# Indexer scores as paired half-array matmuls: unpadded index keys, units reordered by head pair, and the waits that follow

A Trainium2 kernel in raw Bass, reviewed for correctness before it was run.

## The reference

~~~python
import math
import jax
import jax.numpy as jnp
from jax import lax
import numpy as np
D_MODEL = 1024
BATCH = 1
SEQ = 1024
DEPTH = 2
DEC_BATCH = 1
DEC_SEQ = 32
PAST_LEN = 128
CHUNK = 64
Q_BLOCK = 128
N_GROUPS = 4
N_GROUP_HEADS = 4
GROUP_WIDTH = D_MODEL // N_GROUPS
HEAD_DIM = GROUP_WIDTH // N_GROUP_HEADS
MIX_WIDTH = N_GROUPS * GROUP_WIDTH
DIFF_DH = HEAD_DIM // 2
N_IDX_HEADS = 8
IDX_DIM = 64
TOPK_MAX = 256
T5_BUCKETS = 32
T5_MAX_DIST = 128
N_T5_HEADS = 2 * N_GROUP_HEADS
D_FF = 2816
CONV_W = 3
RMS_EPS = 1e-6
SUBLN_EPS = 1e-5
FORGET_BIAS_INIT = 3.0
PROJ_SIZES = (GROUP_WIDTH, GROUP_WIDTH, GROUP_WIDTH,
              GROUP_WIDTH, GROUP_WIDTH, GROUP_WIDTH,
              GROUP_WIDTH, GROUP_WIDTH, GROUP_WIDTH,
              N_IDX_HEADS * IDX_DIM, IDX_DIM, N_IDX_HEADS,
              GROUP_WIDTH, GROUP_WIDTH, GROUP_WIDTH,
              N_GROUP_HEADS)
PROJ_WIDTH = sum(PROJ_SIZES)
kernel_name = 'hybrid_streaming_encoder_step'
def rmsnorm(x, g, eps=RMS_EPS):
    xf = x.astype(jnp.float32)
    y = xf * lax.rsqrt(jnp.mean(xf * xf, axis=-1, keepdims=True) + eps)
    return (y * g.astype(jnp.float32)).astype(x.dtype)
def t5_bucket(rel):
    half = T5_BUCKETS // 2
    max_exact = half // 2
    base = jnp.where(rel > 0, half, 0)
    n = jnp.abs(rel)
    nf = jnp.maximum(n, 1).astype(jnp.float32)
    large = max_exact + (jnp.log(nf / max_exact) / math.log(T5_MAX_DIST / max_exact)
                         * (half - max_exact)).astype(jnp.int32)
    large = jnp.minimum(large, half - 1)
    return base + jnp.where(n < max_exact, n, large)
def split_proj(p):
    outs = []
    o = 0
    for s in PROJ_SIZES:
        outs.append(p[..., o:o + s])
        o += s
    return outs
def stack_rows(rows, i):
    return jnp.stack([r[i] for r in rows], axis=0)
def mix_block(qb, keys, lam, lam_init, subln_g, t5_table, topk):
    q_sb, q_df, q_ds, q_ix, w_ix, q_fx, c_q, pos_q = qb
    k_sb, v_sb, k_df, v_df, k_ds, v_ds, k_ix, k_fx, v_fx, c_k, pos_k = keys
    f32 = jnp.float32
    B, Tq = q_sb.shape[0], q_sb.shape[1]
    rel = pos_k[None, :] - pos_q[:, None]
    chunk_ok = (pos_k[None, :] // CHUNK) <= (pos_q[:, None] // CHUNK)
    scale = HEAD_DIM ** -0.5
    z = jnp.einsum('bqhd,bkhd->bhqk', q_sb.astype(f32), k_sb) * scale
    strict = rel < 0
    log_keep = jnp.where(strict, jax.nn.log_sigmoid(-z), 0.0)
    log_between = lax.cumsum(log_keep, axis=3, reverse=True) - log_keep
    a_sb = jnp.where(strict, jnp.exp(jax.nn.log_sigmoid(z) + log_between), 0.0)
    o_sb = jnp.einsum('bhqk,bkhd->bqhd', a_sb, v_sb)
    tab_df = t5_table[:, :N_GROUP_HEADS].astype(f32).T
    bias_df = tab_df[:, t5_bucket(rel)]
    s_df = jnp.einsum('bqhcd,bkhcd->bchqk', q_df.astype(f32), k_df) * (DIFF_DH ** -0.5) + bias_df
    p_df = jax.nn.softmax(jnp.where(chunk_ok, s_df, -jnp.inf), axis=-1)
    o_df = jnp.einsum('bhqk,bkhd->bqhd', p_df[:, 0] - lam * p_df[:, 1], v_df)
    o_df = rmsnorm(o_df, subln_g, SUBLN_EPS) * (1.0 - lam_init)
    s_ix = jax.nn.relu(jnp.einsum('bqhd,bkd->bqhk', q_ix.astype(f32), k_ix) * (IDX_DIM ** -0.5))
    score = jnp.einsum('bqh,bqhk->bqk', w_ix.astype(f32) * (N_IDX_HEADS ** -0.5), s_ix)
    score = jnp.where(chunk_ok, score, -jnp.inf)
    top_val, top_idx = lax.top_k(score, topk)
    valid = top_val > -jnp.inf
    take = jax.vmap(lambda a, i: a[i])
    k_sel = take(k_ds, top_idx)
    v_sel = take(v_ds, top_idx)
    rel_sel = pos_k[top_idx] - pos_q[None, :, None]
    tab_ds = t5_table[:, N_GROUP_HEADS:].astype(f32).T
    bias_ds = jnp.moveaxis(tab_ds[:, t5_bucket(rel_sel)], 0, 1)
    s_ds = jnp.einsum('bqhd,bqkhd->bhqk', q_ds.astype(f32), k_sel) * scale + bias_ds
    p_ds = jax.nn.softmax(jnp.where(valid[:, None], s_ds, -jnp.inf), axis=-1)
    o_ds = jnp.einsum('bhqk,bqkhd->bqhd', p_ds, v_sel)
    decay = jnp.moveaxis(c_q, -1, 1)[..., :, None] - jnp.moveaxis(c_k, -1, 1)[..., None, :]
    s_fx = jnp.einsum('bqhd,bkhd->bhqk', q_fx.astype(f32), k_fx) * scale + decay
    p_fx = jax.nn.softmax(jnp.where(rel <= 0, s_fx, -jnp.inf), axis=-1)
    o_fx = jnp.einsum('bhqk,bkhd->bqhd', p_fx, v_fx)
    return jnp.concatenate([o.reshape(B, Tq, GROUP_WIDTH) for o in (o_sb, o_df, o_ds, o_fx)], axis=-1)
def trunk_layer(x, past, lw, lam_init, t5_table):
    (g_mix, w_in, b_forget, w_out, lam_q1, lam_k1, lam_q2, lam_k2, diff_subln,
     g_ffn, w_gate, w_up, w_down, conv_w, conv_b) = lw
    (pk_sb, pv_sb, pk_df, pv_df, pk_ds, pv_ds, pk_ix, pk_fx, pv_fx, plogf, pconv) = past
    f32 = jnp.float32
    B, T, _ = x.shape
    P = pk_sb.shape[1]
    L = P + T
    topk = min(TOPK_MAX, L // 4)
    H, D = N_GROUP_HEADS, HEAD_DIM
    hn = rmsnorm(x, g_mix)
    parts = split_proj(jnp.einsum('btd,dn->btn', hn, w_in))
    hd = lambda a: a.reshape(B, T, H, D)
    q_sb, k_sb, v_sb = hd(parts[0]), hd(parts[1]), hd(parts[2])
    q_df = parts[3].reshape(B, T, H, 2, DIFF_DH)
    k_df = parts[4].reshape(B, T, H, 2, DIFF_DH)
    v_df = hd(parts[5])
    q_ds, k_ds, v_ds = hd(parts[6]), hd(parts[7]), hd(parts[8])
    q_ix = parts[9].reshape(B, T, N_IDX_HEADS, IDX_DIM)
    k_ix, w_ix = parts[10], parts[11]
    q_fx, k_fx, v_fx = hd(parts[12]), hd(parts[13]), hd(parts[14])
    logf = jax.nn.log_sigmoid(parts[15].astype(f32) + b_forget.astype(f32))
    cat = lambda old, new: jnp.concatenate([old.astype(f32), new.astype(f32)], axis=1)
    c_all = jnp.cumsum(cat(plogf, logf), axis=1)
    pos_k = jnp.arange(L, dtype=jnp.int32)
    pos_q = pos_k[P:]
    keys = (cat(pk_sb, k_sb), cat(pv_sb, v_sb), cat(pk_df, k_df), cat(pv_df, v_df),
            cat(pk_ds, k_ds), cat(pv_ds, v_ds), cat(pk_ix, k_ix), cat(pk_fx, k_fx),
            cat(pv_fx, v_fx), c_all, pos_k)
    lam = (jnp.exp(jnp.sum(lam_q1.astype(f32) * lam_k1.astype(f32)))
           - jnp.exp(jnp.sum(lam_q2.astype(f32) * lam_k2.astype(f32))) + lam_init)
    qs = (q_sb, q_df, q_ds, q_ix, w_ix, q_fx, c_all[:, P:])
    run = lambda qb: mix_block(qb, keys, lam, lam_init, diff_subln, t5_table, topk)
    if T % Q_BLOCK == 0:
        nb = T // Q_BLOCK
        blk = lambda a: jnp.moveaxis(a.reshape(B, nb, Q_BLOCK, *a.shape[2:]), 1, 0)
        out = lax.map(run, tuple(blk(a) for a in qs) + (pos_q.reshape(nb, Q_BLOCK),))
        mixed = jnp.moveaxis(out, 0, 1).reshape(B, T, MIX_WIDTH)
    else:
        mixed = run(qs + (pos_q,))
    x = x + jnp.einsum('btm,md->btd', mixed.astype(x.dtype), w_out)
    hn = rmsnorm(x, g_ffn)
    u = jnp.einsum('btd,df->btf', hn, w_gate)
    u_pad = jnp.concatenate([pconv.astype(u.dtype), u], axis=1)
    conv = conv_b
    for i in range(CONV_W):
        conv = conv + conv_w[i] * u_pad[:, i:i + T]
    hidden = jax.nn.silu(conv) * jnp.einsum('btd,df->btf', hn, w_up)
    x = x + jnp.einsum('btf,fd->btd', hidden, w_down)
    new_rows = (k_sb, v_sb, k_df, v_df, k_ds, v_ds, k_ix, k_fx, v_fx, logf, u_pad[:, T:])
    return x, new_rows
def setup_inputs(seed: int = 0) -> dict:
    key = jax.random.key(seed)
    ks = jax.random.split(key, 32)
    f32 = jnp.float32
    nrm = lambda k, shape, s=1.0: s * jax.random.normal(k, shape, f32)
    H, D = N_GROUP_HEADS, HEAD_DIM
    cshape = (DEPTH, DEC_BATCH, PAST_LEN, H, D)
    return {
        'x_prompt': nrm(ks[0], (BATCH, SEQ, D_MODEL)),
        'x_sample': nrm(ks[1], (DEC_BATCH, DEC_SEQ, D_MODEL)),
        'cache_sb_k': nrm(ks[2], cshape),
        'cache_sb_v': nrm(ks[3], cshape),
        'cache_diff_k': nrm(ks[4], (DEPTH, DEC_BATCH, PAST_LEN, H, 2, DIFF_DH)),
        'cache_diff_v': nrm(ks[5], cshape),
        'cache_dsa_k': nrm(ks[6], cshape),
        'cache_dsa_v': nrm(ks[7], cshape),
        'cache_dsa_kidx': nrm(ks[8], (DEPTH, DEC_BATCH, PAST_LEN, IDX_DIM)),
        'cache_fox_k': nrm(ks[9], cshape),
        'cache_fox_v': nrm(ks[10], cshape),
        'cache_fox_logf': jax.nn.log_sigmoid(FORGET_BIAS_INIT + nrm(ks[11], (DEPTH, DEC_BATCH, PAST_LEN, H))),
        'state_ffn_conv': nrm(ks[12], (DEPTH, DEC_BATCH, CONV_W - 1, D_FF)),
        'g_mix': 1.0 + nrm(ks[13], (DEPTH, D_MODEL), 0.02),
        'w_in': nrm(ks[14], (DEPTH, D_MODEL, PROJ_WIDTH), D_MODEL ** -0.5),
        'b_forget': FORGET_BIAS_INIT + nrm(ks[15], (DEPTH, H), 0.1),
        'w_out': nrm(ks[16], (DEPTH, MIX_WIDTH, D_MODEL), MIX_WIDTH ** -0.5),
        'lam_q1': nrm(ks[17], (DEPTH, DIFF_DH), 0.1),
        'lam_k1': nrm(ks[18], (DEPTH, DIFF_DH), 0.1),
        'lam_q2': nrm(ks[19], (DEPTH, DIFF_DH), 0.1),
        'lam_k2': nrm(ks[20], (DEPTH, DIFF_DH), 0.1),
        'diff_subln': 1.0 + nrm(ks[21], (DEPTH, HEAD_DIM), 0.02),
        'g_ffn': 1.0 + nrm(ks[22], (DEPTH, D_MODEL), 0.02),
        'w_gate': nrm(ks[23], (DEPTH, D_MODEL, D_FF), D_MODEL ** -0.5),
        'w_up': nrm(ks[24], (DEPTH, D_MODEL, D_FF), D_MODEL ** -0.5),
        'w_down': nrm(ks[25], (DEPTH, D_FF, D_MODEL), D_FF ** -0.5),
        'conv_w': nrm(ks[26], (DEPTH, CONV_W, D_FF), CONV_W ** -0.5),
        'conv_b': nrm(ks[27], (DEPTH, D_FF), 0.01),
        't5_table': nrm(ks[28], (T5_BUCKETS, N_T5_HEADS), 0.5),
        'g_final': 1.0 + nrm(ks[29], (D_MODEL,), 0.02),
    }
def reference(x_prompt, x_sample, cache_sb_k, cache_sb_v, cache_diff_k, cache_diff_v,
              cache_dsa_k, cache_dsa_v, cache_dsa_kidx, cache_fox_k, cache_fox_v, cache_fox_logf,
              state_ffn_conv, g_mix, w_in, b_forget, w_out, lam_q1, lam_k1, lam_q2, lam_k2,
              diff_subln, g_ffn, w_gate, w_up, w_down, conv_w, conv_b, t5_table, g_final):
    H, D = N_GROUP_HEADS, HEAD_DIM
    Bp = x_prompt.shape[0]
    dt = x_prompt.dtype
    empty_past = (jnp.zeros((Bp, 0, H, D), dt), jnp.zeros((Bp, 0, H, D), dt),
                  jnp.zeros((Bp, 0, H, 2, DIFF_DH), dt), jnp.zeros((Bp, 0, H, D), dt),
                  jnp.zeros((Bp, 0, H, D), dt), jnp.zeros((Bp, 0, H, D), dt),
                  jnp.zeros((Bp, 0, IDX_DIM), dt), jnp.zeros((Bp, 0, H, D), dt),
                  jnp.zeros((Bp, 0, H, D), dt), jnp.zeros((Bp, 0, H), jnp.float32),
                  jnp.zeros((Bp, CONV_W - 1, D_FF), dt))
    xp, xs = x_prompt, x_sample
    p_rows = []
    s_rows = []
    for l in range(DEPTH):
        lw = (g_mix[l], w_in[l], b_forget[l], w_out[l], lam_q1[l], lam_k1[l], lam_q2[l], lam_k2[l],
              diff_subln[l], g_ffn[l], w_gate[l], w_up[l], w_down[l], conv_w[l], conv_b[l])
        lam_init = 0.8 - 0.6 * math.exp(-0.3 * l)
        xp, rp = trunk_layer(xp, empty_past, lw, lam_init, t5_table)
        s_past = (cache_sb_k[l], cache_sb_v[l], cache_diff_k[l], cache_diff_v[l],
                  cache_dsa_k[l], cache_dsa_v[l], cache_dsa_kidx[l], cache_fox_k[l],
                  cache_fox_v[l], cache_fox_logf[l], state_ffn_conv[l])
        xs, rs = trunk_layer(xs, s_past, lw, lam_init, t5_table)
        p_rows.append(rp)
        s_rows.append(rs)
    y_prompt = rmsnorm(xp, g_final)
    y_sample = rmsnorm(xs, g_final)
    return (y_prompt, y_sample,
            stack_rows(p_rows, 0), stack_rows(p_rows, 1), stack_rows(p_rows, 2), stack_rows(p_rows, 3),
            stack_rows(p_rows, 4), stack_rows(p_rows, 5), stack_rows(p_rows, 6), stack_rows(p_rows, 7),
            stack_rows(p_rows, 8), stack_rows(p_rows, 9), stack_rows(p_rows, 10),
            stack_rows(s_rows, 0), stack_rows(s_rows, 1), stack_rows(s_rows, 2), stack_rows(s_rows, 3),
            stack_rows(s_rows, 4), stack_rows(s_rows, 5), stack_rows(s_rows, 6), stack_rows(s_rows, 7),
            stack_rows(s_rows, 8), stack_rows(s_rows, 9), stack_rows(s_rows, 10))
_drawn_inputs = setup_inputs
def setup_inputs(seed=0):
    import zlib
    import numpy as np
    out = dict(_drawn_inputs(seed))
    spreads = {}
    factors = {'lam_q1': 3.471,
     'lam_q2': 2.803,
     'lam_k2': 5.456,
     'diff_subln': 4.21,
     'conv_b': 6.68,
     'g_final': 24.592,
     'cache_fox_logf': 4.227,
     'g_ffn': 2.734}
    for name, (base, spread) in spreads.items():
        noise = np.random.default_rng([zlib.crc32(name.encode()), seed]).standard_normal(out[name].shape)
        drawn = base * np.exp(spread * noise) if base else spread * noise
        out[name] = jnp.asarray(drawn.astype(out[name].dtype))
    for name, factor in factors.items():
        out[name] = (out[name] * factor).astype(out[name].dtype)
    return out
~~~

## The kernel before

This version passed the check below.

Parts that the change does not touch are left out, as marked.

~~~python
import math
from collections import namedtuple
from contextlib import contextmanager
import numpy as np
import concourse.bass as bass
import concourse.mybir as mybir
F32 = mybir.dt.float32
F32R = mybir.dt.float32r
ACT = mybir.ActivationFunctionType
ALU = mybir.AluOpType
AX = mybir.AxisListType
QueryBlock = namedtuple("QueryBlock", "n rows keys key0 q0 strip0 tiles")
Dram = namedtuple("Dram", "bias_row strips q k")
class Memory:
    pass
class Item:
    def __init__(self, blk, end=False, st=0, h=0, t0=0, tiles=(), last=False):
        self.blk, self.end, self.st, self.h, self.t0, self.tiles = blk, end, st, h, t0, tiles
        self.first, self.last = t0 == 0, last
        self.i = self.groups = 0
P = 128
D_MODEL = 1024
DEPTH = 2
SEQ = 1024
DEC_SEQ = 32
PAST = 128
GW = 256
HD = 64
NH = 4
NIX = 8
D_FF = 2816
TOPK_PROMPT = 256
TOPK_SAMPLE = 40
RMS_EPS = 1e-6
SUBLN_EPS = 1e-5
BIG = 1e30
TAKEN = -3e38
ROUNDS_OF_8 = 8
SQUARES = 4
RELU_RING = 6
NORM_RING = 10
KC = D_MODEL // P
TOK = SEQ + DEC_SEQ
NT = SEQ // P
KEYS = SEQ + PAST + DEC_SEQ
FC = D_FF // P
PIECE = TOK // 3
BANK = 512
STRIP = 1024
NREL = STRIP + P
COL = dict(sb=0, df=3 * GW, ds=6 * GW, ix=9 * GW, fx=9 * GW + NIX * HD + HD + NIX)
WIDTH = dict(sb=3 * GW, df=3 * GW, ds=3 * GW, ix=NIX * HD + HD + NIX, fx=3 * GW + NH)
MIX = dict(sb=0, df=2, ds=4, fx=6)
W_OUT_SLOT = dict(ds=0, df=1, fx=0, sb=1)
PROJ = COL["fx"] + WIDTH["fx"]
# ... lines 56 to 63 left out
BLOCKS = query_blocks()
TILES = [(i, i * P, P) for i in range(NT)] + [(NT, SEQ, DEC_SEQ)]
C_ID, C_STRICT, C_CAUSAL, C_CHUNK, C_EPS = (i * P for i in range(5))
C_WIDTH = C_EPS + 2
def constants():
# ... lines 69 to 84 left out
    return dict(consts=c, flip=np.ascontiguousarray(np.eye(P, dtype=np.float32)[::-1]), onehot=onehot, lam_init=lam, ones_row=np.ones((1, TOK), np.float32),
                minus_row=-np.ones((1, KEYS), np.float32))
SEM0 = 110
@contextmanager
def phase(nc, *names):
    handles = [nc.alloc_semaphore(n, num=SEM0 + i) for i, n in enumerate(names)]
    yield namedtuple("Semaphores", names)(*handles)
    nc.all_engine_barrier(sems_to_clear=range(SEM0, SEM0 + len(names)))
    for h in handles:
        nc.release_semaphore(h)
# ... lines 95 to 101 left out
def place(nc):
# ... lines 103 to 107 left out
    arena = nc.alloc_sbuf_tensor("arena", [P, total], F32)
    def at(start, *shape):
        n = math.prod(shape)
        assert start + n <= total
        v = arena[:, start:start + n]
        if len(shape) == 2:
            v = v.rearrange("p (a b) -> p a b", a=shape[0])
        if len(shape) == 3:
            v = v.rearrange("p (a b c) -> p a b c", a=shape[0], b=shape[1])
        return v, start + n
    m.xT, h0 = at(0, KC, TOK)
    m.hT, _ = at(h0, KC, TOK)
    m.mix, r1 = at(r0, KC, TOK)
    m.mix_flat = arena[:, r0:r1]
    m.strips, _ = at(r1, NH, STRIP)
    m.load, e = at(r1 + NH * STRIP, 2, D_MODEL)
    m.strips2, _ = at(e, NH, STRIP)
    m.rstd, e = at(r1, TOK)
    m.sq, e = at(e, SQUARES, PIECE)
    m.rows, e = at(e, 2, P)
    m.stage_q, e = at(r0 + 4 * TOK, 2, 2 * NH * P)
    assert e <= r0 + 6 * TOK
    m.stage_k, _ = at(r0 + 7 * TOK, 2, 2, 2 * P)
    m.qixT, e = at(r1, 4, TOK)
    m.kixT, e = at(e, 2, KEYS)
    m.relu, e = at(e, RELU_RING, BANK)
    m.nat, e = at(e, 3, WIDTH["fx"])
    m.cold, e = at(e, 2, GW)
    m.crow, e = at(e, KEYS)
    m.w_group = []
    for i in range(2):
        m.w_group.append(arena[:, total - (2 - i) * w_words:total - (1 - i) * w_words])
    assert e <= total - 2 * w_words
    m.kT, m.kx, m.v, m.bias = [], [], [], []
    slot = NH * STRIP + 2 * KEYS + (NT + 2) * GW
    for i in range(2):
        o = r1 + i * slot
        v, e = at(o, NT + 2, GW)
        m.v.append(v)
        m.kT.append(at(e, 2, KEYS)[0])
        m.kx.append(at(e, NH, KEYS)[0])
        m.bias.append(at(e + 2 * KEYS, NH, STRIP)[0])
    m.soft = m.bias[1][:, 0:2, :]
    m.back = m.bias[1][:, 2:4, :]
    m.q_ring, e = at(r1 + 2 * slot, 3, 2 * NH, P)
    m.w_out = [at(e + i * 2 * D_MODEL, 2, D_MODEL)[0] for i in range(2)]
    m.prob, e = at(h0, 4, STRIP)
    m.probT, e = at(e, 3, 4, P)
    m.onat, e = at(e, 2, GW)
    m.df, e = at(e, 2, GW)
    assert e <= r0
    def own_tensor(name, dtype, start, *shape):
# ... lines 160 to 162 left out
    def split(name, start, *shape):
        return own_tensor(name, F32R, start, *shape)
    m.h_split, e = split("h_split", h0, 2, KC, TOK)
    assert e == r1
    m.norm_ring, _ = own_tensor("norm_ring", F32, r1 + TOK + SQUARES * PIECE + 2 * P, NORM_RING, PIECE)
# ... lines 168 to 173 left out
    m.gu_split, e = split("gate_up_split", e, 2, 2, 2 * KC * P)
    m.u, e = at(e, TOK + 4)
    m.conv, e = at(e, TOK + 2)
    def sb(name, *shape):
        return nc.alloc_sbuf_tensor(name, list(shape), F32)
# ... lines 179 to 184 left out
    m.tailT = sb("conv_tail_rows", 4 * FC, P)
    m.wix = sb("index_weights", P, NT + 1, NIX)
    m.forget = sb("forget_rows", P, NT + 2, NH)
    m.forget_t = sb("forget_temps", P, 2, NT + 1, NH)
# ... lines 189 to 198 left out
    m.ps = nc.alloc_psum_tensor("psum", [P, 8 * BANK], F32)
# ... lines 200 to 326 left out
def stage_norm(nc, m, gain0, load=None, split=False, params=None, product_of=None):
    names = ["squared", "chunk_added", "summed", "stepped", "ready", "scaled", "high", "low", "next_in", "rows_in", "small_in", "turned",
             "kept", "exp_done", "steps", "product_done", "added"]
    with phase(nc, *names) as s, nc.Block() as block:
        @block.sync
        def _(sp):
            if params:
                load_params(sp, m, *params, s.rows_in, s.small_in)
            if load:
                sp.wait_ge(s.next_in, load(sp, s.next_in))
        @block.scalar
        def _(act):
# ... lines 339 to 351 left out
            for p in range(3):
                cols = slice(p * PIECE, (p + 1) * PIECE)
                for c in range(KC):
# ... lines 355 to 357 left out
                    if product_of:
                        act.wait_ge(s.added, p * KC + c + 1)
                    nc.scalar.activation(m.sq[:, i % SQUARES, :] if c else m.rstd[:, cols], m.xT[:, c, cols], ACT.Square
                                         ).then_inc(s.squared, 1)
# ... lines 362 to 377 left out
        def _(pe):
            def product(p):
                for c in range(KC):
                    n = p * KC + c
                    if n >= 5:
                        pe.wait_ge(s.added, n - 4)
                    product_piece(nc, m, product_of, c * 3 + p, bank(m, 3 + n % 5)).then_inc(s.product_done, 1)
            if product_of:
                product(0)
            for p in range(3):
# ... lines 388 to 390 left out
                nc.tensor.matmul(bank(m, p)[:, 0:PIECE], m.ones[:, :], m.rstd[:, p * PIECE:(p + 1) * PIECE],
                                 start=True, stop=True).then_inc(s.summed, 1)
                if params and p == 0:
                    pe.wait_ge(s.rows_in, 80)
# ... lines 395 to 398 left out
        def _(dve):
# ... lines 400 to 421 left out
            def add_product(p):
                for c in range(KC):
                    n = p * KC + c
                    x = m.xT[:, c, p * PIECE:(p + 1) * PIECE]
                    dve.wait_ge(s.product_done, n + 1)
                    nc.vector.tensor_tensor(x, x, bank(m, 3 + n % 5)[:, 0:PIECE], ALU.add).then_inc(s.added, 1)
            def piece_of_xT(p):
                if product_of:
# ... lines 430 to 435 left out
            for p in range(3):
                cols = slice(p * PIECE, (p + 1) * PIECE)
                if p == 1:
                    piece_of_xT(2)
# ... lines 440 to 462 left out
    sp.dma_start(rb[0:2 * FC, :], a["state_ffn_conv"][l, 0].rearrange("r (j p) -> (r j) p", p=P)).then_inc(rows_in, 16)
    sp.dma_start(rb[2 * FC:2 * FC + KC, :], a["g_mix"][l].rearrange("(c p) -> c p", p=P)).then_inc(rows_in, 16)
    sp.dma_start(rb[2 * FC + KC:2 * FC + 2 * KC, :], a["g_ffn"][l].rearrange("(c p) -> c p", p=P)).then_inc(rows_in, 16)
    for i, name in enumerate(("lam_q1", "lam_k1", "lam_q2", "lam_k2")):
        sp.dma_start(m.lamv[:, i, :], a[name][l].partition_broadcast(P)).then_inc(small_in, 16)
    sp.dma_start(m.lam0[:, :], a["lam_init"][l].partition_broadcast(P)).then_inc(small_in, 16)
    sp.dma_start(m.subln[:, :], a["diff_subln"][l].partition_broadcast(P)).then_inc(small_in, 16)
    sp.dma_start(m.bias4[:, :], a["b_forget"][l].partition_broadcast(P)).then_inc(small_in, 16)
def load_w_in(m, a, l, g, slot):
    def load(sp, sem):
        w = m.w_group[slot][:, 0:KC * WIDTH[g]].rearrange("p (c n) -> p c n", c=KC)
        src = a["w_in"][l].rearrange("(c p) n -> p c n", p=P)
        for c in range(0, KC, 2):
            sp.dma_start(w[:, c:c + 2, :], src[:, c:c + 2, COL[g]:COL[g] + WIDTH[g]]).then_inc(sem, 16)
        return 16 * KC // 2
    return load
def stage_project_index(nc, m, a, l, load):
    n_w = WIDTH["ix"]
    w = m.w_group[0][:, 0:KC * n_w].rearrange("p (c n) -> p c n", c=KC)
    k0 = NIX * HD
    names = ["proj_done", "nat_ready", "weights_kept", "turned", "kept", "stored0", "stored1", "stored2",
             "cache_in", "next_in", "zeroed"]
    with phase(nc, *names) as s, nc.Block() as block:
        stored = [s.stored0, s.stored1, s.stored2]
        @block.sync
        def _(sp):
            for r in range(2):
                sp.dma_start(m.cold[:, 0, r * HD:(r + 1) * HD], a["cache_dsa_kidx"][l, 0]).then_inc(s.cache_in, 16)
            n_next = load(sp, s.next_in)
            for i, c0, n in TILES:
                sp.wait_ge(s.nat_ready, i + 1)
                dst = a["p_dsa_kidx"][l, 0, c0:c0 + n, :] if i < NT else a["s_dsa_kidx"][l, 0]
                sp.dma_start(dst, m.nat[0:n, i % 3, k0:k0 + HD]).then_inc(stored[i % 3], 16)
            for r in range(3):
                sp.wait_ge(stored[r], 16 * 3)
            sp.wait_ge(s.next_in, n_next)
        @block.tensor
        def _(pe):
            def turn(i, src, n):
                if i >= 2:
                    pe.wait_ge(s.kept, i - 1)
                for j in (range(5) if i <= NT else [4]):
                    o = (4 + 2 * (i % 2)) * BANK + j * P
                    col = j * P if i <= NT else 0
                    ins = nc.tensor.transpose(m.ps[:, o:o + n], src[0:n, col:col + P], m.ident[0:n, 0:n])
                ins.then_inc(s.turned, 1)
            for i, c0, n in TILES:
                if i >= 2:
                    pe.wait_ge(s.nat_ready, i - 1)
                for c in range(KC):
                    for n0, n1 in ((0, BANK), (BANK, n_w)):
                        o = (i % 2) * 2 * BANK
                        ins = nc.tensor.matmul(m.ps[0:n, o + n0:o + n1], m.hT[:, c, c0:c0 + n], w[:, c, n0:n1],
                                               start=(c == 0), stop=(c == KC - 1))
                ins.then_inc(s.proj_done, 1)
                if i >= 1:
                    pe.wait_ge(s.nat_ready, i)
                    turn(i - 1, m.nat[:, (i - 1) % 3, :], TILES[i - 1][2])
            pe.wait_ge(s.nat_ready, NT + 1)
            turn(NT, m.nat[:, NT % 3, :], DEC_SEQ)
            pe.wait_ge(s.cache_in, 32)
            turn(NT + 1, m.cold[:, 0, :], P)
        @block.scalar
        def _(act):
            for i, c0, n in TILES:
                act.wait_ge(s.proj_done, i + 1)
                if i >= 3:
                    act.wait_ge(s.turned, i - 2)
                    act.wait_ge(s.weights_kept, i - 2)
                    act.wait_ge(stored[i % 3], 16 * (i // 3))
                o = (i % 2) * 2 * BANK
                nc.scalar.copy(m.nat[0:n, i % 3, k0 + HD:n_w + HD], m.ps[0:n, o + k0:o + n_w])
                nc.scalar.copy(m.nat[0:n, i % 3, 0:k0 + HD], m.ps[0:n, o:o + k0 + HD]).then_inc(s.nat_ready, 1)
        @block.gpsimd
        def _(pool):
            nc.gpsimd.memset(m.kixT[:, :, :], 0.0).then_inc(s.zeroed, 1)
        @block.vector
        def _(dve):
            def keep(i, n):
                dve.wait_ge(s.turned, i + 1)
                t = bank(m, 4 + 2 * (i % 2), 2).rearrange("p (j n) -> p j n", n=P)
                kcol = i * P if i < NT else (SEQ + PAST if i == NT else SEQ)
                if i <= NT:
                    nc.vector.tensor_copy(m.qixT[:, :, i * P:i * P + n], t[:, 0:4, 0:n])
                for r in range(2):
                    ins = nc.vector.tensor_copy(m.kixT[64 * r:64 * r + 64, r, kcol:kcol + n], t[64 * r:64 * r + 64, 4, 0:n])
                ins.then_inc(s.kept, 1)
            dve.wait_ge(s.zeroed, 1)
            for i, c0, n in TILES:
                dve.wait_ge(s.nat_ready, i + 1)
                nc.vector.tensor_scalar(m.wix[0:n, i, :], m.nat[0:n, i % 3, k0 + 2 * HD:n_w + HD], NIX ** -0.5, None,
                                        ALU.mult).then_inc(s.weights_kept, 1)
                if i >= 1:
                    keep(i - 1, P)
            keep(NT, DEC_SEQ)
            keep(NT + 1, P)
def taken_rows(m):
    out, o = {}, 0
    for blk in BLOCKS:
        if blk.n == NT:
            out[blk.n] = m.mix[:, 6, 0:blk.keys]
        elif blk.keys > TOPK_PROMPT:
            out[blk.n] = m.mix_flat[:, o:o + blk.keys]
            o += blk.keys
    assert o <= 4 * TOK
    return out
GROUP_ORDER = ["fx", "ds", "df", "sb"]
GROUP_ROW = dict(sb=0, df=1, ds=2, fx=3)
GATES_BLOCK = 5
def projection_plan(blocks):
    tiles, jobs, plan = [], [], []
    for gi, g in enumerate(GROUP_ORDER):
        for i, c0, n in TILES:
            tiles.append((gi, g, i, c0, n))
    waiting, due, begun = list(blocks), 0.0, False
    for t, (gi, g, i, c0, n) in enumerate(tiles):
        if waiting and not begun and t >= due - 1:
            plan.append(("score", (waiting[0], 0)))
            begun = True
        while waiting and t >= due:
            blk = waiting.pop(0)
            if blk.n == GATES_BLOCK:
                plan.append(("gates", blk))
            plan.append(("score", (blk, 1)))
            begun = False
            rounds = (TOPK_PROMPT if blk.n < NT else TOPK_SAMPLE) / TOPK_PROMPT
            due = max(due, t) + rounds * (blk.keys + 70) / 147
            if waiting and t >= due - 1:
                plan.append(("score", (waiting[0], 0)))
                begun = True
        plan.append(("tile", t))
        if t:
            before = tiles[t - 1]
            jobs.append((t - 1,) + before)
            plan.append(("turn", len(jobs) - 1))
            if before[2] == NT:
                jobs.append((None, before[0], before[1], NT + 1, 0, P))
                plan.append(("turn", len(jobs) - 1))
    for blk in waiting:
        plan += [("score", (blk, part)) for part in range(begun, 2)]
        begun = False
    last = tiles[-1]
    jobs.append((len(tiles) - 1,) + last)
    plan.append(("turn", len(jobs) - 1))
    jobs.append((None, last[0], last[1], NT + 1, 0, P))
    plan.append(("turn", len(jobs) - 1))
    return tiles, jobs, plan
def stage_project_select(nc, m, a, l, d, outs, caches, load):
    rows = taken_rows(m)
    tiles, jobs, plan = projection_plan([b for b in BLOCKS[-1:] + BLOCKS[:-1] if b.n in rows])
    units = {}
    n_units = 0
    for what, x in plan:
        if what == "score" and x[1] == 0:
            blk = x[0]
            units[blk.n] = []
            for h in range(NIX):
                for k0 in range(0, blk.keys, BANK):
                    units[blk.n].append((n_units, h, k0, min(k0 + BANK, blk.keys)))
                    n_units += 1
    def units_of(blk, part):
        return units[blk.n][RELU_RING:] if part else units[blk.n][:RELU_RING]
    per_group = len(TILES)
    n_jobs = per_group + 1
    names = ["w_in0", "w_in1", "cache_in0", "cache_in1", "proj_done", "nat_ready", "turned", "kept",
             "stored0", "stored1", "stored2", "staged0", "staged1", "cleared", "gates_kept",
             "scored", "relu_done", "added", "dve_steps", "act_steps", "softened", "logf_done", "logf_turned",
             "scanned", "cache_gates_in", "spread", "next_in"]
    with phase(nc, *names) as s, nc.Block() as block:
        w_in, cache_in = [s.w_in0, s.w_in1], [s.cache_in0, s.cache_in1]
        stored, staged = [s.stored0, s.stored1, s.stored2], [s.staged0, s.staged1]
        def w_of(gi):
            g = GROUP_ORDER[gi]
            return m.w_group[(gi + 1) % 2][:, 0:KC * WIDTH[g]].rearrange("p (c n) -> p c n", c=KC)
        def staged_before(k):
            return sum(1 if jobs[j][0] is None else 2 for j in range(k % 2, k, 2))
        def scratch_k_cols(i, n):
            c = i * P if i < NT else (SEQ + PAST if i == NT else SEQ)
            return slice(c, c + n)
        @block.sync
        def _(sp):
            def load_cold(gi):
                sp.dma_start(m.cold[:, gi % 2, :], caches[GROUP_ORDER[gi]][0][l, 0]).then_inc(cache_in[gi % 2], 16)
            def spread_gates():
                sp.wait_ge(s.logf_done, 1)
# ... lines 648 to 650 left out
                for h in range(NH):
                    e = 64 * (1 - h % 2)
                    q, k = d.q[GROUP_ROW["fx"]], d.k[GROUP_ROW["fx"]]
                    sp.dma_start(q[e:e + 1, h, 0:SEQ], m.crow[h:h + 1, 0:SEQ]).then_inc(s.spread, 16)
                    sp.dma_start(q[e:e + 1, h, SEQ:TOK], m.crow[h:h + 1, SEQ + PAST:KEYS]).then_inc(s.spread, 16)
                    sp.dma_start(q[e + 1:e + 2, h, :], a["ones_row"][:, 0:TOK]).then_inc(s.spread, 16)
                    sp.dma_start(k[e:e + 1, h, :], a["minus_row"][:, 0:KEYS]).then_inc(s.spread, 16)
                    sp.dma_start(k[e + 1:e + 2, h, :], m.crow[h:h + 1, :]).then_inc(s.spread, 16)
            load_w_in(m, a, l, GROUP_ORDER[1], 0)(sp, w_in[1])
# ... lines 660 to 662 left out
            for k, (t, gi, g, i, c0, n) in enumerate(jobs):
# ... lines 664 to 667 left out
                if k == len(jobs) - 4:
                    sp.wait_ge(s.added, n_units)
                    for r in range(3):
                        sp.wait_ge(stored[r], 32 * len(range(r, 2 * per_group, 3)))
                    n_next = load(sp, s.next_in)
                if t is not None:
                    sp.wait_ge(s.nat_ready, t + 1)
# ... lines 675 to 689 left out
                if t is None and gi + 2 < len(GROUP_ORDER):
                    load_cold(gi + 2)
            sp.wait_ge(s.next_in, n_next)
            for r in range(3):
                sp.wait_ge(stored[r], 32 * len(range(r, len(tiles), 3)))
# ... lines 695 to 698 left out
        def _(pe):
            def tile(t):
# ... lines 701 to 703 left out
                if i == 0 and gi > 0:
                    pe.wait_ge(w_in[gi % 2], 64 * ((gi + 1) // 2))
                w, n_w, o = w_of(gi), WIDTH[g], (t % 2) * 2 * BANK
                for c in range(KC):
                    for n0, n1 in ((0, BANK), (BANK, n_w)):
                        ins = nc.tensor.matmul(m.ps[0:n, o + n0:o + n1], m.hT[:, c, c0:c0 + n], w[:, c, n0:n1],
                                               start=(c == 0), stop=(c == KC - 1))
                ins.then_inc(s.proj_done, 1)
            def turn(k):
                t, gi, g, i, c0, n = jobs[k]
                if k >= 2:
                    pe.wait_ge(s.kept, k - 1)
                if t is None:
                    pe.wait_ge(cache_in[gi % 2], 16 * (gi // 2 + 1))
                    src, first = m.cold[:, gi % 2, :], 2
                else:
                    pe.wait_ge(s.nat_ready, t + 1)
                    src, first = m.nat[:, t % 3, :], 0
                for j in range(first, 4):
                    ins = nc.tensor.transpose(bank(m, 4 + k % 2)[:, j * P:j * P + n],
                                              src[0:n, (j - first) * P:(j - first + 1) * P], m.ident[0:n, 0:n])
                ins.then_inc(s.turned, 1)
            def score(blk_part):
                blk, part = blk_part
                for x, h, k0, k1 in units_of(blk, part):
                    if x >= 2:
                        pe.wait_ge(s.relu_done, x - 1)
                    nc.tensor.matmul(bank(m, 6 + x % 2)[0:blk.rows, 0:k1 - k0],
                                     m.qixT[:, h // 2, blk.q0:blk.q0 + blk.rows],
                                     m.kixT[:, h % 2, blk.key0 + k0:blk.key0 + k1], start=True, stop=True
                                     ).then_inc(s.scored, 1)
            def gates(blk):
                pe.wait_ge(s.relu_done, units_of(blk, 0)[-1][0] + 1)
                pe.wait_ge(s.logf_done, 1)
                pe.wait_ge(s.cache_gates_in, 16)
                prompt = [(i, n, c0) for i, c0, n in TILES[:NT]]
                sample = [(NT + 1, P, 0), (NT, DEC_SEQ, PAST)]
                for k, parts in enumerate((prompt, sample)):
                    if k:
                        pe.wait_ge(s.scanned, 1)
                    for slot, n, col in parts:
                        ins = nc.tensor.transpose(bank(m, 6, 2)[0:NH, col:col + n], m.forget[0:n, slot, :], m.ident[0:n, 0:n])
                    ins.then_inc(s.logf_turned, 1)
                pe.wait_ge(s.scanned, 2)
            for what, x in plan:
                {"tile": tile, "turn": turn, "score": score, "gates": gates}[what](x)
        @block.scalar
        def _(act):
            def tile(t):
                gi, g, i, c0, n = tiles[t]
                act.wait_ge(s.proj_done, t + 1)
                if t >= 3:
                    act.wait_ge(s.turned, 1 + next(k for k, j in enumerate(jobs) if j[0] == t - 3))
                    act.wait_ge(stored[t % 3], 32 * (t // 3))
                    if tiles[t - 3][1] == "fx":
                        act.wait_ge(s.gates_kept, t - 2)
                o = (t % 2) * 2 * BANK
                nc.scalar.copy(m.nat[0:n, t % 3, 0:WIDTH[g]], m.ps[0:n, o:o + WIDTH[g]]).then_inc(s.nat_ready, 1)
            def turn(k):
# ... lines 763 to 790 left out
            def score(blk_part):
                blk, part = blk_part
                for x, h, k0, k1 in units_of(blk, part):
                    act.wait_ge(s.scored, x + 1)
                    if x >= RELU_RING:
                        act.wait_ge(s.added, x - RELU_RING + 1)
                    nc.scalar.activation(m.relu[0:blk.rows, x % RELU_RING, 0:k1 - k0], bank(m, 6 + x % 2)[0:blk.rows, 0:k1 - k0],
                                         ACT.Relu, scale=HD ** -0.5).then_inc(s.relu_done, 1)
            act.preload_act_table_set("natural_log_exp_and_others")
            for what, x in plan:
                if what != "gates":
                    {"tile": tile, "turn": turn, "score": score}[what](x)
        @block.gpsimd
        def _(pool):
            nc.gpsimd.memset(m.forget_t[:, 0, NT, :], 0.0)
            for gi, g in enumerate(GROUP_ORDER):
                if gi:
                    for k in (gi * n_jobs, gi * n_jobs + 1):
                        pool.wait_ge(staged[k % 2], 16 * staged_before(k))
                nc.gpsimd.memset(m.stage_k[:, :, :, :], 0.0)
                nc.gpsimd.memset(m.stage_q[:, :, :], 0.0).then_inc(s.cleared, 1)
                if g == "fx":
                    for t, (gi_, g_, i, c0, n) in enumerate(tiles[:per_group]):
                        pool.wait_ge(s.nat_ready, t + 1)
                        nc.gpsimd.tensor_tensor(m.forget_t[0:n, 0, i, :], m.nat[0:n, t % 3, 3 * GW:WIDTH["fx"]],
                                                m.bias4[0:n, :], ALU.add).then_inc(s.gates_kept, 1)
        @block.vector
        def _(dve):
            own = Chain(dve, s.dve_steps)
            def gates():
                dve.wait_ge(s.softened, 1)
                nc.vector.scalar_tensor_tensor(out=m.forget[:, 0:NT + 1, :], in0=m.forget_t[:, 0], scalar=0.0,
                                               in1=m.forget_t[:, 1], op0=ALU.min, op1=ALU.subtract).then_inc(s.logf_done, 1)
                for k, (c0, c1) in enumerate(((0, SEQ), (SEQ, KEYS))):
                    dve.wait_ge(s.logf_turned, k + 1)
                    nc.vector.tensor_tensor_scan(out=m.crow[0:NH, c0:c1], data0=m.ones[0:NH, 0:1].to_broadcast([NH, c1 - c0]),
                                                 data1=bank(m, 6, 2)[0:NH, 0:c1 - c0], initial=0.0, op0=ALU.mult, op1=ALU.add
                                                 ).then_inc(s.scanned, 1)
            for blk in [x[0] for what, x in plan if what == "score" and x[1] == 0]:
                if blk.n == GATES_BLOCK:
                    gates()
                score = rows[blk.n][0:blk.rows, :]
                parts = len(units[blk.n]) // NIX
                for x, h, k0, k1 in units[blk.n]:
                    dve.wait_ge(s.relu_done, x + 1)
                    if h:
                        dve.wait_ge(s.added, x - parts + 1)
                    wh = m.wix[0:blk.rows, blk.n, h:h + 1]
                    src, dst = m.relu[0:blk.rows, x % RELU_RING, 0:k1 - k0], score[:, k0:k1]
                    if h == 0:
                        nc.vector.tensor_scalar(dst, src, wh, None, ALU.mult).then_inc(s.added, 1)
                    else:
                        nc.vector.scalar_tensor_tensor(out=dst, in0=src, scalar=wh, in1=dst,
                                                       op0=ALU.mult, op1=ALU.add).then_inc(s.added, 1)
                dve.wait_ge(s.added, units[blk.n][-1][0] + 1)
                if blk.n < NT:
                    v = score[:, blk.keys - P:blk.keys]
                    own(nc.vector.tensor_tensor(v, v, m.c[:, C_CHUNK:C_CHUNK + P], ALU.subtract))
                for _ in range((TOPK_PROMPT if blk.n < NT else TOPK_SAMPLE) // ROUNDS_OF_8):
                    own(nc.vector.max(m.top[0:blk.rows, :], score))
                    own(nc.vector.match_replace(out=score, in_to_replace=m.top[0:blk.rows, :], in_values=score,
                                                imm_value=TAKEN))
                own(nc.vector.tensor_scalar(score, score, TAKEN / 2, BIG, ALU.is_gt, ALU.mult))
def schedule(maps):
    steps = [(blk, h) for blk in BLOCKS for h in range(maps)]
    items, due = [], []
    for st, (blk, h) in enumerate(steps):
        for t0 in range(0, len(blk.tiles), 4):
            items.append(Item(blk, st=st, h=h, t0=t0, tiles=blk.tiles[t0:t0 + 4], last=t0 + 4 >= len(blk.tiles)))
            due = [(n - 1, e) for n, e in due]
            if due and due[0][0] == 0:
                items.append(due.pop(0)[1])
        if h == maps - 1:
            due.append((3, Item(blk, end=True)))
    items += [e for _, e in due]
    g = 0
# ... lines 867 to 886 left out
def fill_plan(items, n_steps):
    small = NH * sum(blk.keys <= BANK for blk in BLOCKS[:-1])
    plan = {-1: 2}
    for it in items:
# ... lines 891 to 897 left out
def stage_attend(nc, m, d, g, slot, load, product_of=None):
# ... lines 899 to 916 left out
    with phase(nc, *names) as s, nc.Block() as block:
# ... lines 918 to 937 left out
        def _(sp):
            def load_q(j):
                blk = BLOCKS[j]
                sp.dma_start(m.q_ring[:, j % 3, 0:n_maps, 0:blk.rows],
                             d.q[GROUP_ROW[g], :, 0:n_maps, blk.q0:blk.q0 + blk.rows]).then_inc(q_in[j % 3], 16)
            load_q(0)
            load_q(1)
            load_q(2)
            n = load(sp, s.next_in)
            for j in range(3, len(BLOCKS)):
                sp.wait_ge(s.scored, n_maps * (j - 2))
                load_q(j)
            sp.wait_ge(s.next_in, n)
        @block.tensor
        def _(pe):
            def qk(x):
# ... lines 954 to 956 left out
                if product_of and blk.keys > BANK:
                    pe.wait_ge(s.added, early)
                if x >= 2:
                    pe.wait_ge(scores_free, x - 1)
# ... lines 961 to 986 left out
            def fill(i):
                for n in pieces_at(i):
                    if n == early:
                        pe.wait_ge(scores_free, (len(steps) - NH) * per)
                    if n >= 2:
                        pe.wait_ge(s.added, n - 1)
                    product_piece(nc, m, [product_of], n, product_bank(n)).then_inc(s.product_done, 1)
            for x in range(3 if sbk else 2 * per):
# ... lines 995 to 1034 left out
        def copy_item(eng, op, it, sem):
# ... lines 1036 to 1038 left out
            if it.end:
                op(m.mix[:, MIX[g]:MIX[g] + 2, it.blk.q0:it.blk.q0 + n], src[:, 0:2, 0:n]).then_inc(sem, 1)
                return
            if it.groups >= 3:
# ... lines 1043 to 1102 left out
        def _(dve):
# ... lines 1104 to 1107 left out
            def score_map(st, x):
# ... lines 1109 to 1124 left out
                elif fx:
                    nc.vector.tensor_reduce(out=low, in_=z, axis=AX.X, op=ALU.min).then_inc(s.dve_scored, 1)
                else:
                    bias = m.bias[slot][0:n, h, blk.strip0:blk.strip0 + blk.keys]
# ... lines 1129 to 1131 left out
                    nc.vector.tensor_tensor_reduce(out=p, in0=z, in1=bias, scale=1.0, scalar=3e38, op0=ALU.add,
                                                   op1=ALU.min, accum_out=low).then_inc(s.dve_scored, 1)
            def combine(st):
                blk, h = steps[st]
# ... lines 1136 to 1174 left out
            def add_pieces(i):
                for n in pieces_at(i):
                    c, p = divmod(n, 3)
                    x = m.xT[:, c, p * PIECE:(p + 1) * PIECE]
                    dve.wait_ge(s.product_done, n + 1)
                    nc.vector.tensor_tensor(x, x, product_bank(n)[:, 0:PIECE], ALU.add).then_inc(s.added, 1)
            score(0)
            if not sbk:
# ... lines 1183 to 1207 left out
def stage_feed_forward(nc, m, a, l, tail_outs):
    GAP = SEQ + 2
    N_CONV = GAP + DEC_SEQ
    OUT = 3 * KC
# ... lines 1212 to 1232 left out
    with phase(nc, *names) as s, nc.Block() as block:
# ... lines 1234 to 1255 left out
        def _(pe):
# ... lines 1257 to 1265 left out
            def down_products(j):
# ... lines 1267 to 1270 left out
                for n in range(OUT):
                    c, p = divmod(n, 3)
                    if not (is_(j, 1) and n < 3):
                        pe.wait_ge(s.added, (j - 1) * OUT + n - 2)
                    three_passes(bank(m, down_bank[p])[:, 0:PIECE], [m.down_split[:, i, c * P:(c + 1) * P] for i in range(2)],
                                 [m.hid_split[:, i, p * PIECE:(p + 1) * PIECE] for i in range(2)], True, True
# ... lines 1277 to 1330 left out
        def _(dve):
# ... lines 1332 to 1352 left out
            def add_down(j):
                for n in range(OUT):
                    c, p = divmod(n, 3)
                    dve.wait_ge(s.down_done, (j - 1) * OUT + n + 1)
                    x = m.xT[:, c, p * PIECE:(p + 1) * PIECE]
                    nc.vector.tensor_tensor(x, x, bank(m, down_bank[p])[:, 0:PIECE], ALU.add).then_inc(s.added, 1)
            def chunk(j, u):
                if not is_(j, 0):
# ... lines 1361 to 1381 left out
        @block.gpsimd
        def _(pool):
            def ends(j, u):
                if not is_(j, 0):
                    pool.wait_ge(s.conv_steps, j * 3)
                state = m.parB[:, 0:2 * FC].rearrange("p (r j) -> p r j", r=2)
                tail = m.tail[:, :, :, :]
                nc.gpsimd.tensor_copy(m.u[:, GAP:GAP + 2], state[:, :, bass.ds(j, 1)].rearrange("p r j -> p (r j)")
                                      ).then_inc(s.state_set, 1)
                pool.wait_ge(s.gate_kept, j * 3 + 3)
                nc.gpsimd.tensor_copy(tail[:, 0, :, bass.ds(j, 1)].rearrange("p r j -> p (r j)"), m.u[:, SEQ:SEQ + 2])
                nc.gpsimd.tensor_copy(tail[:, 1, :, bass.ds(j, 1)].rearrange("p r j -> p (r j)"),
# ... lines 1394 to 1429 left out
def build(nc, a):
    m = place(nc)
    def scratch(name, *shape):
        return nc.dram_tensor(name, list(shape), F32, kind="Internal").ap()
# ... lines 1434 to 1455 left out
    with nc.Fori(0, DEPTH) as l:
        stage_norm(nc, m, 2 * FC, load_w_in(m, a, l, "ix", 0), params=(a, l))
        stage_project_index(nc, m, a, l, load_w_in(m, a, l, GROUP_ORDER[0], 1))
        stage_project_select(nc, m, a, l, d, outs, caches, load_group("ds", 0, l))
        def loads(*parts):
            return lambda sp, sem: sum(part(sp, sem) for part in parts)
        stage_attend(nc, m, d, "ds", 0, loads(load_group("df", 1, l), load_w_out(m, a, l, "ds")))
# ... lines 1463 to 1469 left out
_INS = ["x_prompt", "x_sample", "cache_sb_k", "cache_sb_v", "cache_diff_k", "cache_diff_v", "cache_dsa_k", "cache_dsa_v",
# ... lines 1471 to 1483 left out
def kernel(**inputs):
# ... lines 1485 to 1492 left out
    for name, x in given.items():
        arrays[f"in_{name}"] = x
        a[name] = nc.dram_tensor(f"in_{name}", x.shape, _mybir.dt.from_np(x.dtype), kind="ExternalInput").ap()
    for name, shape in _outputs():
        a[name] = nc.dram_tensor(f"out_{name}", shape, _mybir.dt.float32, kind="ExternalOutput").ap()
# ... lines 1498 to 1501 left out
~~~

## The change

The index keys are no longer stored as two zero-padded copies, one per head parity. One [128, KEYS] buffer now holds the same 64 key rows in both partition halves, so the memset and its semaphore go away. Each index head contracts over 64 rows. The even head uses partitions 0-63 and the odd head uses 64-127. Score units are reordered so that the two heads of a pair are issued back to back into banks 6 and 7 and can share the PE array, and the PE and Vector waits are rewritten for that order.

~~~diff
--- before.py
+++ after.py
@@ -128,9 +128,10 @@
     m.stage_q, e = at(r0 + 4 * TOK, 2, 2 * NH * P)
     assert e <= r0 + 6 * TOK
     m.stage_k, _ = at(r0 + 7 * TOK, 2, 2, 2 * P)
     m.qixT, e = at(r1, 4, TOK)
-    m.kixT, e = at(e, 2, KEYS)
+    m.kixT, _ = at(e, KEYS)
+    e += 2 * KEYS
     m.relu, e = at(e, RELU_RING, BANK)
     m.nat, e = at(e, 3, WIDTH["fx"])
     m.cold, e = at(e, 2, GW)
     m.crow, e = at(e, KEYS)
@@ -480,9 +481,9 @@
     n_w = WIDTH["ix"]
     w = m.w_group[0][:, 0:KC * n_w].rearrange("p (c n) -> p c n", c=KC)
     k0 = NIX * HD
     names = ["proj_done", "nat_ready", "weights_kept", "turned", "kept", "stored0", "stored1", "stored2",
-             "cache_in", "next_in", "zeroed"]
+             "cache_in", "next_in"]
     with phase(nc, *names) as s, nc.Block() as block:
         stored = [s.stored0, s.stored1, s.stored2]
         @block.sync
         def _(sp):
@@ -532,11 +533,8 @@
                     act.wait_ge(stored[i % 3], 16 * (i // 3))
                 o = (i % 2) * 2 * BANK
                 nc.scalar.copy(m.nat[0:n, i % 3, k0 + HD:n_w + HD], m.ps[0:n, o + k0:o + n_w])
                 nc.scalar.copy(m.nat[0:n, i % 3, 0:k0 + HD], m.ps[0:n, o:o + k0 + HD]).then_inc(s.nat_ready, 1)
-        @block.gpsimd
-        def _(pool):
-            nc.gpsimd.memset(m.kixT[:, :, :], 0.0).then_inc(s.zeroed, 1)
         @block.vector
         def _(dve):
             def keep(i, n):
                 dve.wait_ge(s.turned, i + 1)
@@ -544,11 +542,10 @@
                 kcol = i * P if i < NT else (SEQ + PAST if i == NT else SEQ)
                 if i <= NT:
                     nc.vector.tensor_copy(m.qixT[:, :, i * P:i * P + n], t[:, 0:4, 0:n])
                 for r in range(2):
-                    ins = nc.vector.tensor_copy(m.kixT[64 * r:64 * r + 64, r, kcol:kcol + n], t[64 * r:64 * r + 64, 4, 0:n])
+                    ins = nc.vector.tensor_copy(m.kixT[64 * r:64 * r + 64, kcol:kcol + n], t[64 * r:64 * r + 64, 4, 0:n])
                 ins.then_inc(s.kept, 1)
-            dve.wait_ge(s.zeroed, 1)
             for i, c0, n in TILES:
                 dve.wait_ge(s.nat_ready, i + 1)
                 nc.vector.tensor_scalar(m.wix[0:n, i, :], m.nat[0:n, i % 3, k0 + 2 * HD:n_w + HD], NIX ** -0.5, None,
                                         ALU.mult).then_inc(s.weights_kept, 1)
@@ -615,12 +612,13 @@
     for what, x in plan:
         if what == "score" and x[1] == 0:
             blk = x[0]
             units[blk.n] = []
-            for h in range(NIX):
+            for h0 in range(0, NIX, 2):
                 for k0 in range(0, blk.keys, BANK):
-                    units[blk.n].append((n_units, h, k0, min(k0 + BANK, blk.keys)))
-                    n_units += 1
+                    for h in (h0, h0 + 1):
+                        units[blk.n].append((n_units, h, k0, min(k0 + BANK, blk.keys)))
+                        n_units += 1
     def units_of(blk, part):
         return units[blk.n][RELU_RING:] if part else units[blk.n][:RELU_RING]
     per_group = len(TILES)
     n_jobs = per_group + 1
@@ -725,13 +723,14 @@
                 ins.then_inc(s.turned, 1)
             def score(blk_part):
                 blk, part = blk_part
                 for x, h, k0, k1 in units_of(blk, part):
-                    if x >= 2:
-                        pe.wait_ge(s.relu_done, x - 1)
+                    if x >= 2 and h % 2 == 0:
+                        pe.wait_ge(s.relu_done, x)
+                    half = slice(64 * (h % 2), 64 * (h % 2) + 64)
                     nc.tensor.matmul(bank(m, 6 + x % 2)[0:blk.rows, 0:k1 - k0],
-                                     m.qixT[:, h // 2, blk.q0:blk.q0 + blk.rows],
-                                     m.kixT[:, h % 2, blk.key0 + k0:blk.key0 + k1], start=True, stop=True
+                                     m.qixT[half, h // 2, blk.q0:blk.q0 + blk.rows],
+                                     m.kixT[half, blk.key0 + k0:blk.key0 + k1], start=True, stop=True
                                      ).then_inc(s.scored, 1)
             def gates(blk):
                 pe.wait_ge(s.relu_done, units_of(blk, 0)[-1][0] + 1)
                 pe.wait_ge(s.logf_done, 1)
@@ -833,9 +832,10 @@
                 parts = len(units[blk.n]) // NIX
                 for x, h, k0, k1 in units[blk.n]:
                     dve.wait_ge(s.relu_done, x + 1)
                     if h:
-                        dve.wait_ge(s.added, x - parts + 1)
+                        before = x - 1 if h % 2 else x - 2 * parts + 1
+                        dve.wait_ge(s.added, before + 1)
                     wh = m.wix[0:blk.rows, blk.n, h:h + 1]
                     src, dst = m.relu[0:blk.rows, x % RELU_RING, 0:k1 - k0], score[:, k0:k1]
                     if h == 0:
                         nc.vector.tensor_scalar(dst, src, wh, None, ALU.mult).then_inc(s.added, 1)
~~~

## The check

The check is the build for the chip, then a run in the instruction-level simulator with its race detector on. The run must end, and the outputs must be finite and agree with the reference within bounds. The ways it can end:

A. it passes
B. a data race: two accesses to the same memory (SBUF, PSUM or DRAM) that nothing orders, a PSUM bank conflict among them
C. a semaphore race: a wait that different increments can meet, or an increment or clear that is not ordered with a wait and can change what the wait sees
D. deadlock or hang: instructions wait on each other for ever, whether the build finds the cycle, the simulator stops, or the run times out
E. NaN or inf turns up in an output or on the way
F. wrong values: finite, but they differ from the reference by more than the check allows
G. a read of memory that was never written or still holds another tile's data, or an access out of bounds
H. the build refuses the kernel: no space, an operand or instruction that the hardware rules do not allow, or a check of the builder such as low-precision accumulation
I. the chip stops the program with an error

## The review, before the run

**Paired matmuls and banks 6 and 7 (highest risk).** Each pair adds two units and `n_units` starts at 0, so `x % 2 == h % 2` always holds. Of the score units, bank 6 receives only row tile 0 and bank 7 only row tile 64. The Trainium skill's page on PSUM says that different row tiles must not write one bank at the same time, and here the two row tiles of a pair never share a bank.

The PE waits only on even units, with `pe.wait_ge(s.relu_done, x)`. That covers units 0..x-1, including x-2 (bank 6) and x-1 (bank 7). The odd unit x+1 needs x-1 evacuated, which the same wait covers. `units_of` splits at `RELU_RING` = 6, an even number, so no pair is cut and no odd unit starts a part without its wait.

**ScalarE.** Unit x waits `s.scored >= x + 1`. The skill's TensorE page says concurrent tiles still complete in program order, so the count identifies the unit. Ring slot x % 6 is reused after `s.added >= x - 5`, which means unit x-6 has been consumed. The Vector engine still consumes in x order.

**Accumulation on VectorE.** Within a block, x = base + h0·parts + 2j + h%2.
- For odd h, the previous writer of the chunk is x-1, and the wait is `added >= x`.
- For even h > 0, it is x - 2·parts + 1. With parts = 2, h = 2, j = 1: x = base+6 and before = base+3, which is h = 1, j = 1. With parts = 1, before = x-1.
- h = 0 overwrites the chunk.

Each chunk still sums heads 0 to 7 in order.

**Deadlock.** The stronger PE wait needs the relu of unit x-1, which the PE has already issued. ScalarE follows the same plan order. For a part 0, the relu of base+5 needs `added >= base`, which is the previous block's sums; these come before its top-k rounds. So part 0 drains while VectorE is still selecting. `gates` waits for all of part 0's relus and then for `scanned` 2 before part 1 touches banks 6 and 7. The number of `added` increments is still `n_units`, as SyncE expects.

**kixT contents.** In `nat`, columns 512:576 and 576:640 both hold the key, because the copy to `k0 + HD` duplicates it. Transpose j = 4 therefore yields the key rows in both halves. The cache is loaded twice into `m.cold` for the same reason. `kcol` covers 0..1023, 1024..1151 and 1152..1183, which is all 1184 columns in both halves. No column depended on the memset once the padding was gone.

**Removed semaphore.** `zeroed` had one producer and one waiter, and both are gone. VectorE alone writes `kixT`, and the phase barrier separates it from the earlier users of that memory and from the PE's reads.

**Layout.** `at(e, KEYS)` returns a 2-D view, and `e += 2 * KEYS` keeps `relu`, `nat`, `cold` and `crow` where they were. The second half of the old region is unused.

**Operands.** `qixT[half, h // 2]` holds head h: head 2j in rows 0-63 and head 2j+1 in rows 64-127. Both operands start at the same partition, 0 or 64, which are legal row-tile positions. The output starts at partition 0 with 128 or 32 rows and at most 512 columns. Each matmul starts and stops its own group, so no partial sum is exposed to another group's clear.

**Numerics.** The dropped terms were products with zero, so scores change by rounding at most.

**Least trust.** The fp32 matmul with 64 rows starting at partition 64 deserves it. No other visible matmul uses an operand slice that starts at partition 64, so it depends on the builder inferring the row tile and on the simulator ordering the two tiles' increments. The rules on the pages permit it.

Chances: A 87%, B 3%, C 2%, D 2%, E 1%, F 2%, G 1%, H 2%, I 0%.

Forecast: A.

## The result

The version passed the check. It also gave the right result on a Trainium2 chip.

## An earlier try

An earlier version of this change failed with a data race:

~~~text
RaceCondition: Single-core race (core 0)
READ(arena) without proper synchronization with prior op WRITE(arena) that updates next_in to 32, but this READ only waited on next_in >= 0. Both are SDMA packets (numbered per (queue, engine) ring, over the whole run, in the order their producers registered them): prior is packets on HWDGE queue of SP (qSPDynamicHW) engines 0,1,2,3,4,5,6,7,8,9,10,11,12,13,14,15 (#231 on engine 0); current is packets on HWDGE queue of SP (qSPDynamicHW) engines 0,1,2,3,4,5,6,7,8,9,10,11,12,13,14,15 (#235 on engine 0): same ring (engine 0), but no packet from #231 up to (not including) #235 carries DMB, and a bi [cut]
Prior Instruction I-1421 :  SP DMACopy out=[dt.float32@arena_set+30272:[[51648, 128], [1, 4096]]] in=[dt.float32@bias_strips_set+524288:[[4096, 128], [1, 4096]]] queue=qSPDynamicHW mode=Copy oob_is_err=True cce_op=AluOpType.bypass single_packet=False ant_dge_precooked=True  update:S[next_in]+=16
[cut]
~~~

From that version to this one:

~~~diff
--- before.py
+++ after.py
@@ -123,19 +123,20 @@
     m.load, e = at(r1 + NH * STRIP, 2, D_MODEL)
     m.strips2, _ = at(e, NH, STRIP)
     m.rstd, e = at(r1, TOK)
     m.sq, e = at(e, SQUARES, PIECE)
     m.rows, e = at(e, 2, P)
     m.stage_q, e = at(r0 + 4 * TOK, 2, 2 * NH * P)
     assert e <= r0 + 6 * TOK
     m.stage_k, _ = at(r0 + 7 * TOK, 2, 2, 2 * P)
     m.qixT, e = at(r1, 4, TOK)
-    m.kixT, e = at(e, KEYS)
+    m.kixT, _ = at(e, KEYS)
+    e += 2 * KEYS
     m.relu, e = at(e, RELU_RING, BANK)
     m.nat, e = at(e, 3, WIDTH["fx"])
     m.cold, e = at(e, 2, GW)
     m.crow, e = at(e, KEYS)
     m.w_group = []
     for i in range(2):
         m.w_group.append(arena[:, total - (2 - i) * w_words:total - (1 - i) * w_words])
     assert e <= total - 2 * w_words
     m.kT, m.kx, m.v, m.bias = [], [], [], []
~~~

## Which parts matter

Each of these was run through the same check:

- the change without its part at lines 536 to 538 (from `@block.gpsimd`) of the kernel before: was refused by the build ("IndexError: too many indices for AP: access pattern is 2-dimensional, but 3 were indexed /   line 1501, in kernel: build(nc, a) /   line 1461, in build: stage_project_index(nc, m, a, l, load_w_in(m, a, l, GROUP_ORDER[0], 1))")
- the change without its part at lines 729 to 837 (from `if x >= 2:`) of the kernel before: was refused by the build ("IndexError: too many indices for AP: access pattern is 2-dimensional, but 3 were indexed /   line 1457, in build: stage_project_select(nc, m, a, l, d, outs, caches, load_group("ds", 0, l)) /   line 696, in stage_project_select: @block.tensor")

## Why

**Arena offsets: the place an earlier try got wrong.** The only difference between the failing version and this one is `m.kixT, _ = at(e, KEYS)` followed by `e += 2 * KEYS`, in place of `m.kixT, e = at(e, KEYS)`. The halved buffer may shrink, but `nat` may not slide under what the next stage's early load writes.

The arithmetic relative to `r1` is as follows:
- Slot 0 of the attention buffers holds `v` (10·256 = 2560 words) and `kT` (2·1184 = 2368). `m.bias[0]` then covers 4928..9024. The tool's destination offset 30272 matches, because `r1` is 8448 + 16896 = 25344 and 25344 + 4928 = 30272.
- In this version `qixT` ends at 4224, the reserved key area at 6592 and `relu` at 9664. `nat` starts at 9664, past 9024.
- In the earlier try everything after `kixT` slid down by 1184. `nat` began at 8480, so its slot 0 (8480..9252) lay partly under `m.bias[0]`.

SyncE starts the next stage's load early, at `if k == len(jobs) - 4:`. There are 4·10 = 40 jobs, so this is job 36, which is tile 33 and uses `nat` slot 33 % 3 = 0. The guard `sp.wait_ge(s.added, n_units)` proves that `qixT`, `kixT` and `relu` are finished with. It proves nothing about `nat`, because tile 33 is still to be stored after the load is issued.

The report shows that load's write and a later read on the same SP queue that "only waited on next_in >= 0". The reading instruction is cut off. The store of tile 33 from `nat` is the reader that the layout points to. The Trainium skill's page on DMA states that sharing a queue does not order such transfers.

**Banks 6 and 7.** `x % 2 == h % 2` holds for every unit, so the two row tiles of a pair never write one bank. `pe.wait_ge(s.relu_done, x)` on the even unit frees both banks. Had it stayed at `x - 1`, unit 4 would have waited for 3 relus. Unit 5 would then have entered bank 7 with unit 3 possibly still being read (not run).

**Score accumulation.** With `parts` = 2, the odd unit at h = 1, j = 1 is base+3 and follows base+2 on the same columns. The new wait requires `added >= base + 3`. The old `x - parts + 1` gives base+2, which does not cover base+2 itself (not run).

**Key contents.** Transpose j = 4 puts the key into both partition halves. The `kcol` ranges fill all 1184 columns, so nothing depended on the removed memset except the padding, which is gone.

**What the evidence does not settle.** Both runs with a part left out stopped at "too many indices for AP: access pattern is 2-dimensional, but 3 were indexed". They show that the new shape needs its matching indexing, and nothing about the rewritten waits. No run isolates the pair wait, the unit order or the `before` formula. No timing is shown, so whether the two halves overlap in the array is open.

## On a chip

The check counts a PSUM bank conflict among its races, but nothing shown says whether it runs the two 64-row tiles of a pair at once. The code keeps even heads in bank 6 and odd heads in bank 7, as the rule on row tiles cited in the review asks. A Trainium2 run did give the right result, but nothing shown tells whether the pairs overlapped there.

## The review in hindsight

The forecast was right. Its steps on the rewritten waits hold on recount: the even-unit wait ("covers units 0..x-1") and the worked `before` formula, both with numbers.

One right step could have said more. "`e += 2 * KEYS` keeps `relu`, `nat`, `cold` and `crow` where they were" is true, and with those buffers unmoved it is enough for this version. The review did not ask what the padding protects. Setting `nat` at 9664 against the end of `m.bias[0]` at 9024, beside the early load under `if k == len(jobs) - 4:`, would have shown what the line prevents.

"Least trust" went to the operands that start at partition 64, which the check and the chip both accepted. The arena offset, which this version leaves as it was for the later buffers, is what the earlier try got wrong.

## What to carry to other kernels

When a buffer in a hand-placed arena shrinks, recompute the range of every buffer placed after it and compare each with whatever another stage maps onto the same words. An early prefetch is guarded for the accesses that its waits cover; check whether a neighbour that slides under its destination is among them, since the same DMA queue does not order a later read of those bytes behind the prefetch's write. When matmuls are paired on row tiles, give each tile its own PSUM bank and make the wait before the pair cover both banks.
